# A change to a kernel

A Trainium2 kernel in raw Bass. Each change is traced through the code before it is run; then its result is given, and at the end why.

## The inputs

From the reference program:

~~~python
D_MODEL = 1024
BATCH = 1
SEQ = 512
DEPTH = 2
DEC_BATCH = 8
DEC_SEQ = 1
PAST_LEN = 2048
PAGE_SIZE = 128
PLE_DIM = 256
N_MIXERS = 2
N_A = (DEPTH + 1) // 2
N_B = DEPTH // 2
EPS = 1e-6
ML_HEADS = 4
ML_DV = D_MODEL // ML_HEADS
ML_DK = ML_DV // 2
ML_CHUNK = 64
ML_HK = ML_HEADS * ML_DK
ML_IN = 2 * ML_HK + 2 * D_MODEL + 2 * ML_HEADS
FORGET_BIAS = 3.0
SW_HEADS = 16
SW_KV_HEADS = 4
SW_HD = D_MODEL // SW_HEADS
SW_GROUP = SW_HEADS // SW_KV_HEADS
WINDOW = 128
SW_BLOCK = WINDOW
SW_IN = (SW_HEADS + 2 * SW_KV_HEADS) * SW_HD
ROPE_THETA = 10000.0
D_FF = 2816
CONV_W = 3
kernel_name = "hybrid_mlstm_swa_convffn_decode_step"
_drawn_inputs = setup_inputs
def setup_inputs(seed: int = 0) -> dict:
    key = jax.random.key(seed)
    ks = iter(jax.random.split(key, 32))
    def nrm(shape, scale=1.0):
        return jax.random.normal(next(ks), shape, jnp.float32) * scale
    nbuf = min(WINDOW, PAST_LEN)
    D = D_MODEL
    return {
        "x_prompt": nrm((BATCH, SEQ, D)),
        "x_sample": nrm((DEC_BATCH, DEC_SEQ, D)),
        "p_prompt": nrm((DEPTH, BATCH, SEQ, PLE_DIM)),
        "p_sample": nrm((DEPTH, DEC_BATCH, DEC_SEQ, PLE_DIM)),
        "state_mlstm_C": nrm((N_A, DEC_BATCH, ML_HEADS, ML_DK, ML_DV)),
        "state_mlstm_n": nrm((N_A, DEC_BATCH, ML_HEADS, ML_DK)),
        "state_mlstm_m": nrm((N_A, DEC_BATCH, ML_HEADS)),
        "cache_swa_k": nrm((N_B, DEC_BATCH, nbuf, SW_KV_HEADS, SW_HD)),
        "cache_swa_v": nrm((N_B, DEC_BATCH, nbuf, SW_KV_HEADS, SW_HD)),
        "state_conv": nrm((DEPTH, DEC_BATCH, CONV_W - 1, 2 * D_FF)),
        "g_pre_mix": 1.0 + nrm((DEPTH, D), 0.02),
        "g_post_mix": 1.0 + nrm((DEPTH, D), 0.02),
        "g_pre_ffn": 1.0 + nrm((DEPTH, D), 0.02),
        "g_post_ffn": 1.0 + nrm((DEPTH, D), 0.02),
        "g_ple": 1.0 + nrm((DEPTH, D), 0.02),
        "ml_w_in": nrm((N_A, D, ML_IN), D ** -0.5),
        "ml_b_gate": nrm((N_A, 2 * ML_HEADS), 0.1) + jnp.repeat(jnp.array([0.0, FORGET_BIAS], jnp.float32), ML_HEADS),
        "ml_w_out": nrm((N_A, D, D), D ** -0.5),
        "sw_w_in": nrm((N_B, D, SW_IN), D ** -0.5),
        "sw_sinks": nrm((N_B, SW_HEADS), 0.5),
        "sw_w_out": nrm((N_B, SW_HEADS * SW_HD, D), (SW_HEADS * SW_HD) ** -0.5),
        "ffn_w_up": nrm((DEPTH, D, 2 * D_FF), D ** -0.5),
        "ffn_conv_w": nrm((DEPTH, CONV_W, 2 * D_FF), CONV_W ** -0.5),
        "ffn_conv_b": nrm((DEPTH, 2 * D_FF), 0.02),
        "ffn_w_down": nrm((DEPTH, D_FF, D), D_FF ** -0.5),
        "ple_w_proj": nrm((DEPTH, PLE_DIM, D), PLE_DIM ** -0.5),
        "ple_w_gate": nrm((DEPTH, D, D), D ** -0.5),
    }
def setup_inputs(seed=0):
    import zlib
    import numpy as np
    out = dict(_drawn_inputs(seed))
    spreads = {}
    factors = {'g_post_ffn': 3.377, 'g_ple': 200.0, 'sw_sinks': 8.0}
    for name, (base, spread) in spreads.items():
        noise = np.random.default_rng([zlib.crc32(name.encode()), seed]).standard_normal(out[name].shape)
        drawn = base * np.exp(spread * noise) if base else spread * noise
        out[name] = __import__('jax').numpy.asarray(drawn.astype(out[name].dtype))
    for name, factor in factors.items():
        out[name] = (out[name] * factor).astype(out[name].dtype)
    return out
~~~

## The kernel

This version passes the check below. Parts that the changes do not touch are left out, as marked.

~~~python
from contextlib import ExitStack
import concourse.bass as bass
from concourse import mybir
F32 = mybir.dt.float32
F32R = mybir.dt.float32r
BF16 = mybir.dt.bfloat16
ALU = mybir.AluOpType
ACT = mybir.ActivationFunctionType
AXX = mybir.AxisListType.X
P = 128
D = 1024
KT = D // P
SEQ, DEC = 512, 8
T = SEQ + DEC
HT = T // 2
NL = 2
# ... lines 17 to 19 left out
NB = SEQ // P
# ... lines 21 to 25 left out
FT = 22
UP = 2 * FT
DKH = FT // 2
EKT = 2
KMAX = DKH
# ... lines 31 to 36 left out
SPLIT = 3
# ... lines 38 to 45 left out
NRING, NEXTRA = 3, 5
# ... lines 47 to 71 left out
        _last[_slot] = _c
        _c += 1
READ0, YREAD0, ACC0, SUM, MA0 = {}, {}, {}, {}, {}
_r = _y = _a = _n = _m = 0
# ... lines 76 to 84 stand in the diff
        _m += SPLIT
    if _s == "qkv":
        _a += 1 + KT
    for _h in (0, 1) if _s in ("mout", "sout", "down0", "down1") else (0,) if _s == "qkv" else ():
        _n += 1
        SUM[_s, _h] = _n
XSET = {"kv": 0, "mout": KT, "up0": 2 * KT, "ple0": 4 * KT, "qkv": 6 * KT, "sout": 7 * KT, "up1": 7 * KT + 4 * NB + 1,
        "ple1": 9 * KT + 4 * NB + 1}
SQ0 = {"kv": 0, "up0": KT, "ple0": 3 * KT, "up1": 5 * KT, "ple1": 7 * KT}
ADD0 = {"mout": 0, "down0": 2 * KT, "sout": 4 * KT, "down1": 6 * KT}
# ... lines 95 to 101 stand in the diff
C_SEL = 5 * P
C_THREE = C_SEL + NH * P
C_EYE = C_THREE + DEC
C_ALL = C_EYE + DEC * DEC
SSTEP = 40
STOK = 32 * (NH - 1) + DEC
class Chain:
    def __init__(self, eng, sem):
        self.eng, self.sem, self.n = eng, sem, 0
    def did(self, ins):
        ins.then_inc(self.sem, 1)
        self.n += 1
    def link(self, ins):
        self.did(ins)
        self.eng.wait_ge(self.sem, self.n)
def build(nc, g):
    with ExitStack() as ctx:
        def at(name, shape, offset, dt=F32):
            return nc.alloc_sbuf_tensor_at(name, shape, dt, offset=offset)
        def size(shape, width=4):
# ... lines 122 to 133 left out
        def sem(name):
            return ctx.enter_context(nc.semaphore(name))
# ... lines 136 to 143 left out
        blocks = [KMAX] * NRING + [KT] * NEXTRA
# ... lines 145 to 153 left out
        cg = sb("cg", [P, T])
        cv = sb("cv", [P, T])
        rotated = at("rotated", [P, 2, T], sb.top)
        sq = sb("sq", [P, 2, T])
        acc = sb("acc", [P, T])
        rstd = sb("rstd", [P, T])
# ... lines 160 to 171 left out
        ones = const[:, C_ONES:C_ONES + P]
# ... lines 173 to 179 left out
        sg = [u[:, r, 2:2 + T] for r in range(2)] + [gate_more[:, r, :] for r in range(2)]
# ... lines 181 to 199 left out
        squares_ple = at("squares_ple", [P, 3 * KT // 2, HT], arena)
# ... lines 201 to 285 left out
        sums = psum("sums", [P, 2, 512])
# ... lines 287 to 290 left out
        s_x_tile = [sem(f"x_tile_in{k}") for k in range(3)]
        s_x_mid, s_const_rest = sem("x_middle_in"), sem("const_rest_in")
        s_wg0, s_wg, s_gpart, s_gsum, s_gread = (sem("gate_weights_zero"),
# ... lines 294 to 300 stand in the diff
        s_mm, s_read = sem("chunk_done"), sem("tile_read")
        s_eps, s_h = sem("eps_set"), sem("embedding_added")
        s_xh, s_xr, s_sq, s_squ = sem("x_high"), sem("x_ready"), sem("squared"), sem("squares_summed")
        s_acc, s_ss, s_root, s_rootp = sem("acc_done"), sem("sum_ready"), sem("root_ready"), sem("pre_root_ready")
        s_yr, s_dve, s_act = sem("y_read"), sem("dve_step"), sem("act_step")
# ... lines 306 to 349 left out
        def tokens(q):
            return slice(q * HT, (q + 1) * HT)
# ... lines 352 to 371 left out
        def square(stage, q, k):
            if stage[:2] == "up":
                return squares_up[int(stage[2])][:, KT * q + k, :]
            if q == 0 and k < KT // 2:
                return sg[k // 2][:, tokens(k % 2)]
            return squares_ple[:, KT * q + k - KT // 2, :]
# ... lines 378 to 405 left out
        def turned(gi):
# ... lines 407 to 410 left out
        HALF = KT // 2 * P
# ... lines 412 to 516 left out
        def _(pool):
# ... lines 518 to 594 left out
            for layer in range(NL):
                up, down, ple = f"up{layer}", f"down{layer}", f"ple{layer}"
# ... lines 597 to 614 left out
                if layer == 0:
                    pool.wait_ge(s_mm, CHUNK0["ple0"] + 1 + NEXTRA)
                    nc.gpsimd.memset(qpad[:], 0.0).then_inc(s_qz, 1)
                    for dst, src in ((sinks[:], g.sinks), (cos_t[:], g.cos_t), (sin_t[:], g.sin_t)):
                        pool.dma_start(dst, src).then_inc(s_swc, 16)
# ... lines 620 to 627 left out
                    pool.wait_ge(s_ss, SUM["qkv", 0])
                    nc.gpsimd.memset(acc[:], 0.0).then_inc(s_acc, 1)
# ... lines 630 to 635 left out
        def _(act):
            chain = Chain(act, s_act)
            def high(stage, k):
# ... lines 639 to 641 left out
                nc.scalar.activation(wH[j][:, 0:n], raw[j][:, 0:n], ACT.Copy).then_inc(s_high, 1)
# ... lines 643 to 645 left out
            def root(stage, q, dst):
                act.wait_ge(s_ss, SUM[stage, q])
                nc.scalar.activation(dst[:, tokens(q)], sums[:, q, 0:HT], ACT.Sqrt, bias=eps[:, 0:1],
                                     scale=1.0 / D).then_inc(s_root, 1)
# ... lines 650 to 659 stand in the diff
                                     scale=gains[:, layer, norm, k:k + 1]).then_inc(s_xh, 1)
                nc.scalar.activation(square(stage, q, k), h[:, k, tokens(q)], ACT.Square).then_inc(s_sq, 1)
            def y_unit(stage, y, c, q, layer, norm):
                if stage[:4] == "down":
# ... lines 664 to 675 left out
                if k >= 2:
                    act.wait_ge(s_acc, acc0 + k - 1)
                nc.scalar.activation(sq[:, k % 2, tokens(q)], src, ACT.Square).then_inc(s_yr, 1)
            def first_high(c, half):
                act.wait_ge(s_raw[c] if half else s_raw0[c], 16)
                part = slice(half * HALF, (half + 1) * HALF)
                nc.scalar.activation(wH[c][:, part], raw[c][:, part], ACT.Copy).then_inc(s_high if half else s_high0, 1)
# ... lines 683 to 687 left out
            for k in range(KT):
# ... lines 689 to 700 left out
                nc.scalar.activation(xH[:, k, :], h[:, k, :], ACT.Copy,
                                     scale=gains[:, 0, G_PRE_MIX, k:k + 1]).then_inc(s_xh, 1)
            for k in range(SQA):
                nc.scalar.activation(squares[:, k, :], h[:, k, :], ACT.Square).then_inc(s_sq, 1)
            high("kv", 2)
            act.wait_ge(s_part, 1)
            nc.scalar.activation(gpart[:], sums[:, 0, 0:HT], ACT.Copy).then_inc(s_gpart, 1)
            high("kv", 3)
            act.wait_ge(s_squ, KT)
            nc.scalar.activation(halves(rstd[:]), sums[:, :, 0:HT], ACT.Sqrt, bias=eps[:, 0:1],
                                 scale=1.0 / D).then_inc(s_root, 1)
# ... lines 712 to 746 left out
            def numerators(n):
                for b in range(NB):
                    if b % 2 == 0:
                        act.wait_ge(s_den, 2 * n + b // 2 + 1)
                    nc.scalar.activation(ytok[n % 2][:, b, :], num_bank(b)[:, 0:DV], ACT.Copy,
                                         scale=rden[:, NB * (n % 2) + b:NB * (n % 2) + b + 1]).then_inc(s_nr, 1)
# ... lines 753 to 755 left out
            def x_high(n):
                act.wait_ge(s_afin, n + 2)
                for k in (2 * n, 2 * n + 1):
                    nc.scalar.activation(xH[:, k, :], o_tile(k), ACT.Copy).then_inc(s_xh, 1)
# ... lines 760 to 779 left out
            def feed_forward(layer, mixer, y, beside):
                up, down, pw, ple = f"up{layer}", f"down{layer}", f"pw{layer}", f"ple{layer}"
# ... lines 782 to 806 left out
                y_unit(mixer, y, 5, 1, layer, G_POST_MIX)
                inputs(up, 7, 0, layer, G_PRE_FFN)
                y_unit(mixer, y, 6, 1, layer, G_POST_MIX)
                y_unit(mixer, y, 7, 1, layer, G_POST_MIX)
                root(mixer, 1, cg)
                pre_root(up, 0)
                for k in range(KT):
# ... lines 814 to 820 stand in the diff
                def hid_high(p):
                    act.wait_ge(s_gated, FT * layer + p + 1)
                    nc.scalar.activation(touch[:], eps[:], ACT.Copy)
                    nc.scalar.activation(hidH[:, p, :], cv[:], ACT.Copy).then_inc(s_hh, 1)
                for c in range(UP):
                    if c > SPLIT:
                        high(*ahead(up, c + 2))
                    r, dst = c % 2, (cg, cv)[c % 2]
                    if r:
                        act.wait_ge(s_cc, UP * layer + c)
                        nc.scalar.activation(cg[:], cg[:], ACT.Silu).then_inc(s_silu, 1)
# ... lines 832 to 836 left out
                    nc.scalar.activation(dst[:], u[:, r, 2:], ACT.Identity, bias=taps[:, r, 3:4],
                                         scale=taps[:, r, 2:3]).then_inc(s_ca, 1)
                hid_high(FT - 1)
                for c in range(COUNT[down] - 2):
                    high(down, c + 2)
                    if c == 4:
                        act.wait_ge(s_p, 16 * (layer + 1))
                        nc.scalar.activation(pH[:], pin[:], ACT.Copy).then_inc(s_ph, 1)
                    if c % 2:
                        k = c // 2
                        act.wait_ge(s_mm, CHUNK0[down] + c + 1)
                        src = bank(down, k)[:, :, 0:HT]
                        nc.scalar.activation(halves(y_down[:, k, :]), src, ACT.Copy,
                                             scale=gains[:, layer, G_POST_FFN, k:k + 1])
                        if k >= 2:
                            act.wait_ge(s_acc, ACC0[down] + k)
                        nc.scalar.activation(halves(sq[:, k % 2, :]), src, ACT.Square).then_inc(s_yr, 1)
                high(pw, 0)
                load_sqrt()
                def p_copy(j):
                    for q in range(2):
# ... lines 858 to 861 left out
                        nc.scalar.activation(pwo[:, j, tokens(q)], p_bank(j)[:, q, 0:HT], ACT.Copy).then_inc(s_pwr, 1)
                def ple_input(k, q):
                    inputs(ple, k, q, layer, G_PLE)
                y_unit(down, y_down, KT - 1, 0, layer, G_POST_FFN)
                root(down, 0, cg)
                for k in range(3):
                    ple_input(k, 0)
                high(pw, 1)
# ... lines 870 to 877 stand in the diff
                ple_input(6, 0)
                p_copy(3)
                ple_input(7, 0)
                high(ple, 0)
                p_copy(4)
# ... lines 883 to 902 stand in the diff
                    act.wait_ge(s_read, READ0[ple] + c + 1)
                    nc.scalar.activation(sg[c % 4], sg[c % 4], ACT.Sigmoid).then_inc(s_sig, 1)
                def last_sigmoid():
                    for i, piece in enumerate(PIECES):
                        act.wait_ge(s_read, READ0[ple] + KT + i)
                        nc.scalar.activation(sg[3][:, piece], sg[3][:, piece], ACT.Sigmoid).then_inc(s_sig, 1)
                def next_high(c):
                    if layer + 1 < NL:
                        act.wait_ge(s_h, KT * layer + c + 1)
                        nc.scalar.activation(pxH[:, c, :], h[:, c, :], ACT.Copy,
                                             scale=gains[:, layer + 1, G_PRE_MIX, c:c + 1]).then_inc(s_xh, 1)
                        if c >= 2:
                            act.wait_ge(s_acc, ACC0["qkv"] + c)
                        nc.scalar.activation(sq[:, c % 2, :], h[:, c, :], ACT.Square).then_inc(s_psq, 1)
# ... lines 917 to 980 left out
            for c in range(COUNT["qkv"]):
# ... lines 982 to 991 left out
                if c == 0:
                    act.wait_ge(s_ss, SUM["qkv", 0])
                    nc.scalar.activation(halves(rstd[:]), sums[:, :, 0:HT], ACT.Sqrt, bias=eps[:, 0:1],
                                         scale=1.0 / D).then_inc(s_root, 1)
# ... lines 996 to 1009 left out
        def _(pe):
# ... lines 1011 to 1037 left out
            def free_after(stage, k0):
                r = READ0[stage]
                if stage == "kv":
                    if k0 == SPLIT:
                        pe.wait_ge(s_gread, 1)
                    else:
                        pe.wait_ge(s_read, r + (k0 - 3 if k0 < SPLIT + 3 else k0 - 1))
                elif stage[:2] == "up" or stage[:3] == "ple":
# ... lines 1046 to 1082 stand in the diff
                    j = 2 * (k % 2) + q
                    mm = nc.tensor.matmul(sums[32 * j:32 * j + 32, 0, 0:HT], wg[:, k, :], h[:, k, tokens(q)],
                                          start=(k < 2), stop=(k >= KT - 2), skip_group_check=True)
                return mm
            def first_product(c, k, w, xpart, start=False):
                for q in range(2):
                    nc.tensor.matmul(bank("kv", c)[:, q, 0:HT], w[SLOT[c]][:, k * P:k * P + P], xpart[:, k, tokens(q)],
# ... lines 1090 to 1155 left out
            def memory_query(b):
                pe.wait_ge(s_cnew, b + 1)
                for n in range(NH):
                    mm = nc.tensor.matmul(sums[32 * n:32 * n + DEC, 1, 0:DV], qmask[:, b % 2, n, :],
                                          cring[:, b % 2, n, :], start=b == 0, stop=b == DEC - 1,
                                          skip_group_check=True)
# ... lines 1162 to 1250 left out
            def mixer_units(stage, q, between):
                for k0 in range(KT):
# ... lines 1253 to 1259 left out
                    if n >= 4:
                        pe.wait_ge(s_yr, YREAD0[stage] + n - 3)
# ... lines 1262 to 1278 left out
            def first_half(stage, c, freed, between=lambda k: None):
                weights_ready(CHUNK0[stage] + c)
                pe.wait_ge(*freed)
                out = bank(stage, c)[:, 0, 0:HT]
                for k in range(KT):
                    if c == 0:
                        pe.wait_ge(s_xr, XSET[stage] + k + 1)
                    mm = half_product(CHUNK0[stage] + c, k, X, k, 0, out, k == 0, k == KT - 1)
                    between(k)
                mm.then_inc(s_ma, 1)
            def second_half(stage, c, k0, k1):
                out = bank(stage, c)[:, 1, 0:HT]
                for k in range(k0, k1):
                    if c == 0:
                        pe.wait_ge(s_xr, XSET[stage] + KT + k + 1)
                    mm = half_product(CHUNK0[stage] + c, k, X, k, 1, out, k == 0, k == KT - 1)
                if k1 == KT:
                    mm.then_inc(s_mm, 1)
# ... lines 1297 to 1303 left out
            def feed_forward(layer, mixer, beside):
                up, down, pw, ple = f"up{layer}", f"down{layer}", f"pw{layer}", f"ple{layer}"
                mixer_units(mixer, 0, beside)
                def between(c, k):
                    if (c, k) == (0, 4):
# ... lines 1309 to 1329 stand in the diff
                d0, hid = CHUNK0[down], (hidH, hidL)
                for k0 in range(KT - 1):
                    for part in range(2):
                        c = d0 + 2 * k0 + part
                        if k0 == 0:
                            pe.wait_ge(s_hid, FT * layer + (part + 1) * DKH)
                        weights_ready(c)
                        if part == 0:
                            if k0 < 2:
                                pe.wait_ge(s_read, READ0[up] + UP - 1 + k0)
                            else:
                                pe.wait_ge(s_yr, YREAD0[down] + k0 - 1)
# ... lines 1342 to 1345 left out
                pe.wait_ge(s_yr, YREAD0[down] + KT - 2)
                for q in range(2):
                    out = bank(down, KT - 1)[:, q, 0:HT]
                    for part in range(2):
# ... lines 1350 to 1352 left out
                        for k in range(DKH):
                            mm = half_product(c, k, hid, part * DKH + k, q, out, k == 0 and part == 0,
                                              k == DKH - 1 and part == 1)
                            if q == 1 and part == 0 and k == 4:
                                y_sum(down, 0)
# ... lines 1358 to 1361 left out
                pe.wait_ge(s_pr, layer + 1)
                for j in range(KT):
                    c, jj = CHUNK0[pw] + j // 4, j % 4
                    if jj == 0:
                        weights_ready(c)
                    for q in range(2):
                        if j >= 2:
                            pe.wait_ge(s_pwr, 2 * KT * layer + 2 * (j - 2) + q + 1)
# ... lines 1370 to 1395 stand in the diff
                        chunk(ple, c, X)
                    else:
                        last_chunk(ple)
            feed_forward(0, "mout", lambda c: None)
            def turn_values():
                pe.wait_ge(s_read, READ0["qkv"] + 2)
                pe.wait_ge(s_side, KT)
                pe.wait_ge(s_root, ROOT["qkv", 0])
# ... lines 1404 to 1410 left out
            def window_scores(gi):
# ... lines 1412 to 1422 left out
                for e in range(2):
                    for half in range(2):
# ... lines 1425 to 1428 left out
                        nc.tensor.matmul(banks[half][:, e, at0 + 2 * HD - HD * m + k0:at0 + 3 * HD], queries[r, gp, m * P:m * P + P],
                                         qk[r, gp // 2, k0:HD * m + HD], start=e == 0, stop=False,
                                         skip_group_check=True)
# ... lines 1432 to 1504 left out
            def first_chunks():
                def tiles(c, k0, k1):
# ... lines 1507 to 1521 left out
                mm.then_inc(s_ss, 1)
# ... lines 1523 to 1572 left out
        def _(dve):
            chain = Chain(dve, s_dve)
            def low(stage, k):
                c = CHUNK0[stage] + k
                j, n = SLOT[c], depth(c) * P
# ... lines 1578 to 1594 stand in the diff
                nc.vector.scalar_tensor_tensor(out=xL[:, k, tokens(q)], in0=h[:, k, tokens(q)],
                                               scalar=gains[:, layer, norm, k:k + 1],
                                               in1=xH[:, k, tokens(q)].bitcast(F32), op0=ALU.mult, op1=ALU.subtract
                                               ).then_inc(s_xr, 1)
# ... lines 1599 to 1627 left out
            def add_unit(stage, c, q):
                dve.wait_ge(s_yr, YREAD0[stage] + KT * q + c + 1)
                dve.wait_ge(s_acc, ACC0[stage] + 1 + KT * q + c)
                nc.vector.tensor_tensor(acc[:, tokens(q)], acc[:, tokens(q)], sq[:, c % 2, tokens(q)], ALU.add
                                        ).then_inc(s_acc, 1)
            def clear_acc():
                nc.vector.memset(acc[:], 0.0).then_inc(s_acc, 1)
            def first_low(c, half):
                dve.wait_ge(s_high if half else s_high0, c + 1)
                part = slice(half * HALF, (half + 1) * HALF)
# ... lines 1638 to 1654 left out
            for k in range(SQA, KT):
                nc.vector.tensor_tensor(squares[:, k, :], h[:, k, :], h[:, k, :], ALU.mult).then_inc(s_sq, 1)
            dve.wait_ge(s_sq, KT)
            chain.did(nc.vector.tensor_tensor(squares[:, 0:4, :], squares[:, 0:4, :], squares[:, 4:8, :], ALU.add))
            low("kv", 2)
            dve.wait_ge(s_dve, chain.n)
# ... lines 1661 to 1667 stand in the diff
                    dve.wait_ge(s_gsum, 1)
                    nc.vector.scalar_tensor_tensor(out=halves(cg[0:GROWS, :]), in0=sums[0:GROWS, :, 0:HT], scalar=1.0,
                                                   in1=halves(rstd[0:GROWS, :]), op0=ALU.mult, op1=ALU.mult
# ... lines 1671 to 1673 left out
                    chain.did(nc.vector.tensor_scalar(ig, cg[0:NH, :], gbias[0:NH, 0:1], None, ALU.add))
                    chain.link(nc.vector.tensor_scalar(fg, cg[GATE2:GATE2 + NH, :],
# ... lines 1676 to 1698 left out
            def turn_blocks(group, n0, n1):
                for n in range(n0, n1):
                    a, b = divmod(n, 4)
                    rows, features = slice(32 * b, 32 * b + 32), slice(32 * a, 32 * a + 32)
                    if group == 0:
                        dst = ktok[rows, :, :, features].rearrange("p j n f -> p n j f")
                        src = kvq[features, 0:NH, 0:SEQ].rearrange("p n (j b t) -> p b n j t", b=4, t=32)[:, b]
                    else:
                        i, m = 4 * group, 2 * (group - 1)
                        dst = vtok[rows, :, m:m + 2, 0:2 * P].rearrange("p j n (h a f) -> p a n h j f", h=2, f=32)[:, a]
# ... lines 1709 to 1712 left out
            def rows_to_columns(out, rows):
                blocks = rows.rearrange("p (j b t) -> p j b t", b=4, t=32)
# ... lines 1715 to 1865 left out
            def sample_outputs():
# ... lines 1867 to 1872 left out
                dve.wait_ge(s_dve, chain.n)
# ... lines 1874 to 1896 left out
            def feed_forward(layer, mixer, y, beside):
                up, down, pw, ple = f"up{layer}", f"down{layer}", f"pw{layer}", f"ple{layer}"
                for c in range(KT):
# ... lines 1900 to 1902 left out
                    if c < KT - 1:
                        add_unit(mixer, c, 0)
                dve.wait_ge(s_cw, 32 * (layer + 1))
                for j in range(CW - 1):
                    chain.did(nc.vector.tensor_tensor(prev[:, :, j, :], prev[:, :, j, :],
                                                      convw[:, :, j:j + 1].to_broadcast([P, UP, DEC]), ALU.mult))
                dve.wait_ge(s_dve, chain.n)
# ... lines 1910 to 1916 stand in the diff
                step(2, 0)
                add_unit(mixer, 1, 1)
                step(3, 0)
                step(4, 0)
                add_unit(mixer, 2, 1)
                low(up, 0)
                step(5, 0)
                add_unit(mixer, 3, 1)
                step(6, 0)
                low(up, 1)
                step(7, 0)
                add_unit(mixer, 4, 1)
                step(8, 0)
                step(9, 0)
# ... lines 1931 to 1941 stand in the diff
                low(up, 3)
                pre_one_over(up, 1)
                def read_up(c):
# ... lines 1945 to 1948 left out
                def conv(c):
                    r, dst = c % 2, (cg, cv)[c % 2]
# ... lines 1951 to 1954 left out
                    nc.vector.scalar_tensor_tensor(out=dst[:, 0:SEQ], in0=ur[:, 1:SEQ + 1], scalar=taps[:, r, 1:2],
                                                   in1=dst[:, 0:SEQ], op0=ALU.mult, op1=ALU.add).then_inc(s_c1, 1)
# ... lines 1957 to 1959 left out
                    nc.vector.scalar_tensor_tensor(out=dst[:, 0:SEQ], in0=ur[:, 0:SEQ], scalar=taps[:, r, 0:1],
                                                   in1=dst[:, 0:SEQ], op0=ALU.mult, op1=ALU.add).then_inc(s_cc, 1)
                    if r:
                        dve.wait_ge(s_silu, FT * layer + c // 2 + 1)
                        dve.wait_ge(s_cc, UP * layer + c + 1)
                        nc.vector.tensor_tensor(cv[:], cg[:], cv[:], ALU.mult).then_inc(s_gated, 1)
# ... lines 1966 to 1979 left out
                for c in range(COUNT[down] - 2):
# ... lines 1981 to 1984 left out
                    if c % 2:
                        k = c // 2
                        dve.wait_ge(s_yr, YREAD0[down] + k + 1)
                        dve.wait_ge(s_acc, ACC0[down] + k + 1)
                        nc.vector.tensor_tensor(acc[:], acc[:], sq[:, k % 2, :], ALU.add).then_inc(s_acc, 1)
                low(pw, 0)
                dve.wait_ge(s_yr, YREAD0[down] + KT)
                dve.wait_ge(s_acc, ACC0[down] + KT)
# ... lines 1993 to 2011 stand in the diff
                pre_one_over(ple, 1)
                for c in range(2):
                    gate_read(c)
                low(ple, 4)
                gate_read(2)
                low(ple, 5)
# ... lines 2018 to 2020 left out
                def embed_square(c):
                    dve.wait_ge(s_psq, c + 1)
                    dve.wait_ge(s_acc, ACC0["qkv"] + c + 1)
                    nc.vector.tensor_tensor(acc[:], acc[:], sq[:, c % 2, :], ALU.add).then_inc(s_acc, 1)
                def gated_sum(c):
# ... lines 2026 to 2029 left out
                    nc.vector.tensor_tensor(cv[:], sg[c % 4], pwo[:, c, :], ALU.mult).then_inc(s_side, 1)
                    dve.wait_ge(s_side, KT * layer + c + 1)
                    nc.vector.tensor_tensor(h[:, c, :], h[:, c, :], cv[:], ALU.add).then_inc(s_h, 1)
# ... lines 2033 to 2040 left out
                def last_chunk():
                    n, c = KT * (layer + 1), KT - 1
                    def read(i):
                        piece, q = PIECES[i], int(i > 0)
                        from0 = slice(piece.start - HT * q, piece.stop - HT * q)
                        if i == 0:
                            dve.wait_ge(s_ma, MA0[ple] + SPLIT + 1)
# ... lines 2048 to 2051 left out
                    def gate(i):
                        piece = PIECES[i]
                        dve.wait_ge(s_sig, n + i)
                        nc.vector.tensor_tensor(cv[:, piece], sg[3][:, piece], pwo[:, c, piece], ALU.mult).then_inc(s_side, 1)
                    def add(i):
                        piece = PIECES[i]
                        dve.wait_ge(s_side, n + i)
                        nc.vector.tensor_tensor(h[:, c, piece], h[:, c, piece], cv[:, piece], ALU.add).then_inc(s_h, 1)
# ... lines 2060 to 2221 left out
                    dve.wait_ge(s_xh, XSET["sout"] + 4 * NB + 1)
                    nc.vector.tensor_tensor(xL[:, :, SEQ:T], att[:, :, SEQ:T], xH[:, :, SEQ:T].bitcast(F32), ALU.subtract
                                            ).then_inc(s_xr, 1)
# ... lines 2225 to 2231 stand in the diff
                if c == 2:
                    turned_values()
                g = c + 1 - FIRST
# ... lines 2235 to 2296 left out
    half = HD // 2
# ... lines 2298 to 2302 left out
def kernel(**inputs):
# ... lines 2304 to 2310 left out
    both = lambda x, y: _features(np, np.concatenate([x, y], axis=0))
    hk = NH * P
    gates = 2 * hk + 2 * D + np.arange(2 * NH)
    kv = seq(hk, NH) + seq(2 * hk, KT)
# ... lines 2315 to 2317 left out
    qkv = seq((NQ + NKV) * HD, 2) + seq(NQ * HD, 2) + list(qcols.reshape(KT, P))
# ... lines 2319 to 2326 left out
    for layer in range(NL):
# ... lines 2328 to 2382 left out
    rows = o["newrows"].reshape(NL, P, FT, 2, 2 + DEC).transpose(0, 4, 3, 2, 1).reshape(NL, 2 + DEC, UP * P)
# ... lines 2384 to 2395 left out
~~~

## The check

Each version is built for the chip and then run in the instruction-level simulator with its race detector on. The run must end, and the outputs must be finite and agree with the reference within bounds. A version can fail by a data race, a semaphore race, a deadlock, NaN or inf, wrong values, a read of memory that it has not written, or a refusal by the build. The simulator fills memory that was never written with NaN and refuses most reads of bytes that still belong to an earlier tile.

## Change 1, to the kernel above

~~~diff
--- before.py
+++ after.py
@@ -76,9 +76,9 @@
 for _s in ORDER:
     READ0[_s], YREAD0[_s], ACC0[_s], MA0[_s] = _r, _y, _a, _m
     if _s in ("mout", "sout"):
-        _y, _a, _m = _y + 2 * KT, _a + 2 * KT, _m + KT
+        _y, _a, _m = _y + 2 * KT, _a + 2 * KT + 1, _m + KT
     elif _s[:4] == "down":
-        _y, _a, _m = _y + KT + 1, _a + KT + 1, _m + 1
+        _y, _a, _m = _y + KT + 1, _a + KT + 2, _m + 1
     elif _s[:2] != "pw":
         _r += COUNT[_s]
     if _s[:2] == "up" or _s[:3] == "ple":
@@ -95,7 +95,7 @@
 ROOT = {("kv", 0): 1, ("mout", 0): 2, ("mout", 1): 3, ("down0", 0): 4, ("down0", 1): 5, ("qkv", 0): 6,
         ("sout", 0): 7, ("sout", 1): 8, ("down1", 0): 9, ("down1", 1): 10}
 PREROOT = {(s, q): 2 * i + q + 1 for i, s in enumerate(("up0", "ple0", "up1", "ple1")) for q in range(2)}
-GROUPED = {sq: n + 1 for n, sq in enumerate(sq for sq in PREROOT if sq[0][:2] != "up" or sq[1])}
+FOLDED = {sq: n + 1 for n, sq in enumerate(PREROOT)}
 POST = {"up0": "mout", "ple0": "down0", "up1": "sout", "ple1": "down1"}
 G_PRE_MIX, G_POST_MIX, G_PRE_FFN, G_POST_FFN, G_PLE = range(5)
 C_IDENT, C_ONES, C_CAUSAL, C_BAND = 0, P, 2 * P, 3 * P
@@ -294,7 +294,6 @@
                                                           sem("gate_weights_ready"), sem("gate_parts_read"),
                                                           sem("gate_rows"), sem("gate_rows_read"))
         s_part, s_sqadd = sem("gate_parts_done"), sem("squares_added")
-        s_psum, s_psumr = sem("pre_squares_by_group"), sem("pre_squares_by_group_read")
         s_fold = sem("pre_squares_added")
         s_raw0 = [sem(f"first_weights_in{c}") for c in range(2)]
         s_high0, s_low0 = sem("first_weights_high"), sem("first_weights_low")
@@ -650,10 +649,7 @@
             def pre_root(stage, q):
                 act.wait_ge(s_squ, KT + PREROOT[stage, q])
                 nc.scalar.activation(rstd[:, tokens(q)], sums[:, q, 0:HT], ACT.Sqrt, bias=eps[:, 0:1],
-                                     scale=1.0 / (32 * D if (stage, q) in GROUPED else D)).then_inc(s_rootp, 1)
-            def group_sums(stage, q):
-                act.wait_ge(s_psum, GROUPED[stage, q])
-                nc.scalar.activation(square(stage, q, 0), sums[:, q, 0:HT], ACT.Copy).then_inc(s_psumr, 1)
+                                     scale=1.0 / D).then_inc(s_rootp, 1)
             def inputs(stage, k, q, layer, norm):
                 act.wait_ge(s_added, ADD0[POST[stage]] + KT * q + k + 1)
                 nc.scalar.activation(xH[:, k, tokens(q)], h[:, k, tokens(q)], ACT.Copy,
@@ -814,7 +810,6 @@
                     inputs(up, k, 1, layer, G_PRE_FFN)
                     if k == 2:
                         high(up, 3)
-                group_sums(up, 1)
                 pre_root(up, 1)
                 high(up, 4)
                 high(up, 5)
@@ -870,8 +865,8 @@
                 y_unit(down, y_down, KT - 1, 1, layer, G_POST_FFN)
                 ple_input(3, 0)
                 p_copy(0)
+                ple_input(4, 0)
                 root(down, 1, cg)
-                ple_input(4, 0)
                 p_copy(1)
                 p_copy(2)
                 ple_input(5, 0)
@@ -883,20 +878,17 @@
                 p_copy(5)
                 high(ple, 1)
                 ple_input(0, 1)
-                group_sums(ple, 0)
                 p_copy(6)
                 high(ple, 2)
                 ple_input(1, 1)
                 p_copy(7)
-                ple_input(2, 1)
+                for k in range(2, KT - 1):
+                    ple_input(k, 1)
                 pre_root(ple, 0)
-                ple_input(3, 1)
-                for k in range(4, KT):
-                    ple_input(k, 1)
+                ple_input(KT - 1, 1)
                 high(ple, 3)
-                group_sums(ple, 1)
+                pre_root(ple, 1)
                 high(ple, 4)
-                pre_root(ple, 1)
                 for c in range(5, KT):
                     high(ple, c)
                 def sigmoid(c):
@@ -1046,37 +1038,18 @@
                     pe.wait_ge(s_read, r + (k0 - 2 if k0 < SPLIT + 2 else k0 - 1))
                 elif r + k0 >= 2:
                     pe.wait_ge(s_read, r + k0 - 1)
-            def square_group(stage, q, part):
-                pe.wait_ge(s_sq, SQ0[stage] + KT * q + 4 * part + 4)
-                if part == 0:
-                    pe.wait_ge(s_root, ROOT[POST[stage], q])
-                for j in range(4):
-                    mm = nc.tensor.matmul(sums[32 * j:32 * j + 32, q, 0:HT], ones[:, 0:32], square(stage, q, 4 * part + j),
-                                          start=(part == 0), stop=(part == 1), skip_group_check=True)
-                if part:
-                    mm.then_inc(s_psum, 1)
             def square_sum(stage, q):
-                if (stage, q) in GROUPED:
-                    pe.wait_ge(s_psumr, GROUPED[stage, q])
-                else:
-                    pe.wait_ge(s_root, ROOT[POST[stage], q])
-                    pe.wait_ge(s_fold, int(stage[2]) + 1)
+                pe.wait_ge(s_root, ROOT[POST[stage], q])
+                pe.wait_ge(s_fold, FOLDED[stage, q])
                 nc.tensor.matmul(sums[:, q, 0:HT], ones, square(stage, q, 0), start=True, stop=True).then_inc(s_squ, 1)
             def y_sum(stage, q):
-                whole = q == 0
-                n = KT if q == 0 or stage[:4] == "down" else 2 * KT - 1
+                n = KT + q if stage[:4] == "down" else KT + KT * q
                 pe.wait_ge(s_acc, ACC0[stage] + 1 + n)
                 if q == 0:
                     pe.wait_ge(s_root, ROOT[stage, 0] - 1)
                     if stage[:4] == "down":
                         pe.wait_ge(s_rootp, PREROOT["up" + stage[4], 1])
-                mm = nc.tensor.matmul(sums[:, q, 0:HT], ones, acc[:, tokens(q)], start=True, stop=whole)
-                if whole:
-                    mm.then_inc(s_ss, 1)
-                    return
-                pe.wait_ge(s_yr, YREAD0[stage] + (KT * (q + 1) if stage[:4] != "down" else KT + q))
-                nc.tensor.matmul(sums[:, q, 0:HT], ones, sq[:, (KT - 1) % 2, tokens(q)], start=False, stop=True
-                                 ).then_inc(s_ss, 1)
+                nc.tensor.matmul(sums[:, q, 0:HT], ones, acc[:, tokens(q)], start=True, stop=True).then_inc(s_ss, 1)
             X = (xH, xL)
             def gate_parts(k):
                 for q in range(2):
@@ -1309,21 +1282,19 @@
                         y_sum(mixer, 0)
                 mixer_units(mixer, 1, between)
                 y0 = YREAD0[mixer]
-                first_half(up, 0, (s_yr, y0 + (15 if layer else 13)),
-                           lambda k: y_sum(mixer, 1) if k == 1 else square_sum(up, 0) if k == 3 else None)
+                def norm_sums(k):
+                    if k == 3:
+                        y_sum(mixer, 1)
+                        square_sum(up, 0)
+                first_half(up, 0, (s_yr, y0 + (15 if layer else 13)), norm_sums)
                 first_half(up, 1, (s_yr, y0 + 15))
                 first_half(up, 2, (s_yr, y0 + 16))
-                for k in range(4):
+                for k in range(6):
                     for c in range(SPLIT):
                         second_half(up, c, k, k + 1)
-                square_group(up, 1, 0)
-                square_group(up, 1, 1)
-                for c in range(2):
-                    second_half(up, c, 4, 5)
                 square_sum(up, 1)
-                second_half(up, 2, 4, 5)
                 for c in range(SPLIT):
-                    second_half(up, c, 5, KT)
+                    second_half(up, c, 6, KT)
                 for c in range(SPLIT, UP):
                     free_after(up, c)
                     chunk(up, c, X)
@@ -1370,26 +1341,22 @@
                         for k in range(EKT):
                             mm = half_product(c, EKT * jj + k, (pH, pL), k, q, p_bank(j)[:, q, 0:HT], k == 0, k == EKT - 1)
                         mm.then_inc(s_mm if jj == 3 and q == 1 else s_pw, 1)
-                    if j == 0:
+                    if j == 1:
                         y_sum(down, 1)
-                    if j == 5:
-                        square_group(ple, 0, 0)
-                        square_group(ple, 0, 1)
                 yd = YREAD0[down]
-                square_sum(ple, 0)
                 first_half(ple, 0, (s_yr, yd + KT - 1))
                 first_half(ple, 1, (s_pwr, 2 * KT * (layer + 1)))
                 first_half(ple, 2, (s_pwr, 2 * KT * (layer + 1)))
-                for k in range(3):
+                second_half(ple, 0, 0, 1)
+                square_sum(ple, 0)
+                for c in range(1, SPLIT):
+                    second_half(ple, c, 0, 1)
+                for k in range(1, 6):
                     for c in range(SPLIT):
                         second_half(ple, c, k, k + 1)
-                square_group(ple, 1, 0)
-                square_group(ple, 1, 1)
-                for c in range(SPLIT):
-                    second_half(ple, c, 3, 4)
                 square_sum(ple, 1)
                 for c in range(SPLIT):
-                    second_half(ple, c, 4, KT)
+                    second_half(ple, c, 6, KT)
                 for c in range(SPLIT, KT):
                     free_after(ple, c)
                     if layer + 1 < NL or c < KT - 1:
@@ -1578,17 +1545,50 @@
                 dve.wait_ge(s_high, c + 1)
                 nc.vector.tensor_tensor(wL[j][:, 0:n], raw[j][:, 0:n], wH[j][:, 0:n].bitcast(F32),
                                         ALU.subtract).then_inc(s_low, 1)
-            def one_over(stage, q, dst):
+            def invert(rows, scratch):
+                blocks = rows.shape[-1] // 32
+                whole = 32 * blocks
+                blocked, turned = (t[:, 0:whole].rearrange("p (b t) -> p b t", t=32) for t in (rows, scratch))
+                column = turned[:, :, 0:1]
+                chain.did(nc.vector.transpose(turned, blocked))
+                chain.did(nc.vector.reciprocal(rows[:, whole:], rows[:, whole:]))
+                dve.wait_ge(s_dve, chain.n)
+                chain.link(nc.vector.reciprocal(column, column))
+                chain.link(nc.vector.transpose(blocked, column.to_broadcast([P, blocks, 32])))
+            def one_over(stage, q, dst, scratch):
                 dve.wait_ge(s_root, ROOT[stage, q])
-                chain.link(nc.vector.reciprocal(dst, dst))
+                invert(dst, scratch)
             def pre_one_over(stage, q):
                 dve.wait_ge(s_rootp, PREROOT[stage, q])
-                chain.link(nc.vector.reciprocal(rstd[:, tokens(q)], rstd[:, tokens(q)]))
-            def fold_squares(stage, q):
+                invert(rstd[:, tokens(q)], cg[:, tokens(q)])
+            def fold_squares(stage, q, between=lambda: None):
                 dve.wait_ge(s_sq, SQ0[stage] + KT * q + KT)
                 tiles = squares_up[int(stage[2])][:, KT * q:KT * q + KT, :]
                 for n in (4, 2):
                     chain.link(nc.vector.tensor_tensor(tiles[:, 0:n, :], tiles[:, 0:n, :], tiles[:, n:2 * n, :], ALU.add))
+                between()
+                nc.vector.tensor_tensor(tiles[:, 0, :], tiles[:, 0, :], tiles[:, 1, :], ALU.add).then_inc(s_fold, 1)
+            def fold_embedding_squares(stage, part):
+                half = KT // 4
+                tiles = square(stage, 0, 0), square(stage, 0, 1)
+                if part < 2:
+                    early, late = sg[part], squares_ple[:, half * part:half * part + half, :].rearrange("p k t -> p (k t)")
+                    dve.wait_ge(s_sq, SQ0[stage] + KT)
+                    chain.did(nc.vector.tensor_tensor(early, early, late, ALU.add))
+                    return
+                dve.wait_ge(s_dve, chain.n)
+                if part == 2:
+                    chain.did(nc.vector.tensor_tensor(sg[0], sg[0], sg[1], ALU.add))
+                else:
+                    nc.vector.tensor_tensor(tiles[0], tiles[0], tiles[1], ALU.add).then_inc(s_fold, 1)
+            def fold_late_squares(stage, part):
+                tiles = squares_ple[:, KT // 2:KT // 2 + KT, :]
+                dve.wait_ge(s_sq, SQ0[stage] + KT + (KT // 2 if part == 0 else KT))
+                if part == 0:
+                    chain.did(nc.vector.tensor_tensor(tiles[:, 0:2, :], tiles[:, 0:2, :], tiles[:, 2:4, :], ALU.add))
+                    return
+                chain.link(nc.vector.tensor_tensor(tiles[:, 4:6, :], tiles[:, 4:6, :], tiles[:, 6:8, :], ALU.add))
+                chain.link(nc.vector.tensor_tensor(tiles[:, 0:2, :], tiles[:, 0:2, :], tiles[:, 4:6, :], ALU.add))
                 nc.vector.tensor_tensor(tiles[:, 0, :], tiles[:, 0, :], tiles[:, 1, :], ALU.add).then_inc(s_fold, 1)
             def x_low(stage, k, q, layer, norm):
                 dve.wait_ge(s_xh, XSET[stage] + KT * q + k + 1)
@@ -1661,7 +1661,7 @@
             chain.link(nc.vector.tensor_tensor(squares[:, 0:2, :], squares[:, 0:2, :], squares[:, 2:4, :], ALU.add))
             nc.vector.tensor_tensor(squares[:, 0, :], squares[:, 0, :], squares[:, 1, :], ALU.add).then_inc(s_sqadd, 1)
             low("kv", 3)
-            one_over("kv", 0, rstd[:])
+            one_over("kv", 0, rstd[:], cg[:])
             fg, ig, ea = u[0:NH, 0, 0:T], cv[0:NH, :], u[0:NH, 1, 0:T]
             def kv_gates():
                     dve.wait_ge(s_rows0, 2)
@@ -1910,7 +1910,7 @@
                 chain.link(nc.vector.tensor_tensor(prev[:, :, 0, :], prev[:, :, 0, :], prev[:, :, 1, :], ALU.add))
                 add_unit(mixer, KT - 1, 0)
                 step = residual(mixer, up, y, layer, G_PRE_FFN)
-                one_over(mixer, 0, cg[:, tokens(0)])
+                one_over(mixer, 0, cg[:, tokens(0)], rstd[:, tokens(0)])
                 step(0, 0)
                 step(1, 0)
                 add_unit(mixer, 0, 1)
@@ -1931,11 +1931,12 @@
                 low(up, 2)
                 add_unit(mixer, 5, 1)
                 add_unit(mixer, 6, 1)
-                fold_squares(up, 0)
+                fold_squares(up, 0, lambda: add_unit(mixer, KT - 1, 1))
                 dve.wait_ge(s_pad, layer + 1)
-                one_over(mixer, 1, cg[:, tokens(1)])
+                one_over(mixer, 1, cg[:, tokens(1)], rstd[:, tokens(1)])
                 for k in range(KT + 2):
                     step(k, 1)
+                fold_squares(up, 1)
                 pre_one_over(up, 0)
                 for c in range(2):
                     first_read(up, c, u[:, c, 2:])
@@ -1993,19 +1994,29 @@
                 nc.vector.tensor_tensor(acc[:, tokens(0)], acc[:, tokens(0)], sq[:, (KT - 1) % 2, tokens(0)], ALU.add
                                         ).then_inc(s_acc, 1)
                 step = residual(down, ple, y_down, layer, G_PLE)
-                one_over(down, 0, cg[:, tokens(0)])
+                one_over(down, 0, cg[:, tokens(0)], rstd[:, tokens(0)])
                 for k in range(KT + 2):
                     step(k, 0)
+                    if k == 5:
+                        dve.wait_ge(s_yr, YREAD0[down] + KT + 1)
+                        dve.wait_ge(s_acc, ACC0[down] + KT + 1)
+                        nc.vector.tensor_tensor(acc[:, tokens(1)], acc[:, tokens(1)], sq[:, (KT - 1) % 2, tokens(1)], ALU.add
+                                                ).then_inc(s_acc, 1)
                     if k == 6:
                         low(pw, 1)
-                one_over(down, 1, cg[:, tokens(1)])
+                one_over(down, 1, cg[:, tokens(1)], rstd[:, tokens(1)])
                 for k in range(KT + 2):
                     step(k, 1)
-                    if k in (1, 3, 4):
-                        low(ple, {1: 0, 3: 1, 4: 2}[k])
+                    if k in (0, 2, 3):
+                        low(ple, {0: 0, 2: 1, 3: 2}[k])
+                    if 4 <= k < KT:
+                        fold_embedding_squares(ple, k - 4)
+                    if k == KT:
+                        fold_late_squares(ple, 0)
                 def gate_read(c):
                     (scaled_read if c > 1 else second_read)(ple, c, sg[c % 4])
                 pre_one_over(ple, 0)
+                fold_late_squares(ple, 1)
                 for c in range(2):
                     first_read(ple, c, sg[c])
                 low(ple, 3)
@@ -2225,7 +2236,7 @@
             for c in range(COUNT["qkv"]):
                 if c == 0:
                     low("qkv", 2)
-                    one_over("qkv", 0, rstd[:])
+                    one_over("qkv", 0, rstd[:], cg[:])
                 scaled_read("qkv", c, vs[:, c, :] if c < 2 else u[:, c % 2, 0:T], scale=QK_SCALE if c >= 4 else 1.0)
                 if 0 < c < COUNT["qkv"] - 1:
                     low(*ahead("qkv", c + 2))
~~~

### Trace

1. Hunks, in order.
 - Tables: `ACC0` advances by 2*KT+1 for mixers and KT+2 for downs. `FOLDED` replaces `GROUPED`.
 - Semaphores `s_psum` and `s_psumr` go.
 - ACT: `pre_root` always scales by 1/D, and `group_sums` goes. `ple_input(4, 0)` moves ahead of `root(down, 1, cg)`, and the `pre_root(ple, ·)` calls move.
 - PE: `square_group` goes, `square_sum` waits on `s_root` and `s_fold`, and `y_sum` is one matmul. The calls move in the up, pw and ple sections.
 - DVE: `invert` (32x32 transposes with a scratch buffer), `fold_embedding_squares`, `fold_late_squares`, a `between` hook in `fold_squares`, one extra last add into `acc` per stage, and `low(ple, 0..2)` earlier.

2. `s_acc` counts. A mixer has one clear, eight adds for q=0 and now eight for q=1 (the hook adds unit 7): 17 = 2*KT+1. A down has one clear, seven whole adds, one q=0 add and one new q=1 add: 10 = KT+2. `y_sum` waits ACC0+1+n: mixer 9 and 17, down 9 and 10. Each equals the count with the needed add included. The dropped `s_yr` wait is implied, because each last add waits for its own square: +16 for the mixer, KT+1 for down. The clears are partly left out; `y_sum` still signals `s_ss` after its only read of `acc`, so a clear gated on that sum remains ordered.

3. `s_fold` order. `PREROOT` enumerates up0 q0, q1, ple0 q0, q1, and so on, giving 1, 2, 3, 4. DVE issues `fold_squares(up, 0)`, `fold_squares(up, 1)`, embedding part 3 and late part 1 in that order. PE's `s_squ` order is the same, so KT + `PREROOT` agrees.

4. Do the folds sum the right tiles? For up q=1 the slice is 8:16 and `square(up, 1, 0)` is tile 8. For ple q=0, squares 0,1 are `sg[0]`, 2,3 are `sg[1]`, and 4..7 are `squares_ple` 0..3. Part 0 adds tiles 0:2 flattened to 520 columns to `sg[0]`, part 1 adds 2:4 to `sg[1]`, part 2 adds the two, part 3 adds the halves: eight squares in `square(ple, 0, 0)`. For ple q=1 the slice is 4:12: 0:2 += 2:4, 4:6 += 6:8, 0:2 += 4:6, 0 += 1, landing in `squares_ple[:, 4]`, which is `square(ple, 1, 0)`. The full ones matmul then sums once over partitions, so 1/D is correct without the factor 32.

5. DVE read-after-write. The Trainium skill's VectorE page says the drain does not make a same-engine read-after-write safe. Parts 2 and 3 wait `chain.n`, covering the preceding `chain.did`; the late part 1 links twice before its final add, and those links also cover part 0. In `fold_squares` both links finish before the hook, and the hook touches only `acc` and `sq`.

6. `invert` arithmetic. For 260 columns there are 8 blocks, 256 columns and a remainder of 4; for 520, 16 blocks and a remainder of 8. All rows carry the same sum, because ones writes 128 partitions. After the block transpose, partition t of each 32 holds value t in every column. The reciprocal of column 0 of each block, broadcast with step 0 and transposed, restores rows of reciprocals. The skill gives the DVE transpose as independent 32x32 blocks, SBUF to SBUF. The remainder reciprocal touches disjoint columns, and the wait covers both before the column is read. The scratch is fully written before its column is read.

7. Is each scratch free? `one_over(mixer, q)` writes `rstd[:, tokens(q)]`. ACT's `pre_root(up, q)` writes the same bytes only after `s_squ`, hence after `s_fold` for that q, which DVE issues after the linked `invert`. For down the same chain goes through folds 3 and 4. `pre_one_over(up, 1)` scribbles on `cg[:, tokens(1)]` after the two `first_read` calls. Could ACT already be writing `cg` for conv chunk 0? Its input `u[:, 0, 2:]` is whole only after the second-half read, which comes later on DVE as `read_up`. The exact ACT wait is left out. For kv and qkv, `cg` is taken before the reads that follow on DVE; no printed line has another user then.

8. Up-section liveness. ACT runs `inputs(up, 7, 0)`, y units 6 and 7, `root(mixer, 1)`, `pre_root(up, 0)`, inputs q=1, `pre_root(up, 1)`. DVE's fold 1 needs eight squares and, in the hook, y unit 7; both precede the root. PE at k=3 then has `s_acc` 17 and fold 1. `square_sum(up, 1)` after k=5 needs fold 2, which needs `inputs(up, 7, 1)`, behind `pre_root(up, 0)`. No cycle forms.

9. Pw section. After j=1, `y_sum(down, 1)` waits for DVE's add at k=5. If step(5, 0) contains `x_low` for tile 3, or even 4, ACT must already have issued that input. `ple_input(3, 0)` and now `ple_input(4, 0)` both stand before `root(down, 1, cg)`; `p_copy(0)` needs only j=0. `low(pw, 1)` at k=6 is needed from j=4, beyond that point. It goes through.

10. Ple section. `low(ple, 0)` at k=0 needs ACT past `ple_input(7, 0)` and `p_copy(3)`; the q=0 steps and PE supply both. `low(ple, 2)` at k=3 needs `ple_input(1, 1)`'s predecessors only: `ple_input(0, 1)` and `p_copy(6)`. `square_sum(ple, 0)` needs fold 3 at k=7. Steps through 7 add tile 6 and lower tile 5, given the KT+2 trips, and `ple_input` 2..6 all precede `pre_root(ple, 0)`. Step 9 needs `ple_input(7, 1)`, after that root, which no longer blocks. Fold 4 follows `pre_one_over(ple, 0)`; PE's `square_sum(ple, 1)` comes after k=5 and waits for that.

11. PSUM and reuse. `square_sum` writes `sums[:, q]` after `s_root` shows the post-norm root has read it. `y_sum(down, 0)` waits `s_rootp` for up q=1, releasing both halves. `first_read(ple, 0, sg[0])` overwrites folded squares only after `s_rootp`, which follows PE's read.

12. Forecast: no fault is found. The riskiest new access is the borrowed `cg` and `rstd`; the fold-to-`s_squ`-to-`pre_root` chain closes the `rstd` case, and DVE order before `read_up` closes the `cg` case as far as printed. The residual doubt is a left-out user of `cg` or a builder rule on a broadcast transpose input.

Verdict before the run: it passes the check (chance of passing: 80 in 100).

### Result

The version failed with a data race.

~~~text
PsumBankConflict: PSUM bank conflict (core 0): Activation READ(tile0) and the earlier PE WRITE(tile0) both use PSUM bank 1, partitions 0-31, and nothing orders them: the earlier instruction is PE instruction #4881 and engine Activation is only synchronized with PE instructions through #4862.
Prior Instruction I-7731 :  PE Matmult out=[dt.float32@tile0_set+512:[[1024, 128], [1, 260]]] in=[dt.float32r@pH_78_set+260:[[1040, 128], [1, 260]], dt.float32r@wH0_52_set+256:[[1408, 128], [1, 128]]] start_tensor_calc=True stop_tensor_calc=False tile_size=(128, 128) tile_position=(0, 0) 
Current Instruction I-1505 : ACT Activation wait:S[chunk_done]>=92 out=[dt.float32@y_down_81_set+3900:[[4160, 128], [1, 260]]] in=[dt.float32@tile0_set+512:[[1024, 128], [1, 260]], 0, dt.float32@front_71_set+31:[[216, 128], [1, 1]], 0] func=ActivationFunctionType.Copy 
~~~

## Trying a fix

ACT's Copy reads bank 1 of `tile0` and writes `y_down` at 3900 = 7*520 + 260, so it is `y_unit(down, y_down, KT - 1, 1, ...)`. Its wait, `chunk_done` 92, covers PE only through #4862. The earlier write, PE #4881, takes `pH` at 260 and weight column 256: tile 2, hence jj = 1, k = 0, q = 1. `j = 1` waits for no `s_pwr`. Before the change, `y_sum(down, 1)` stood after `j == 0` and waited for `s_yr` at KT+1, which also held `j = 1` off this bank. The change dropped that wait and moved the call behind `j == 1`. Step 2 proved the sum's input only. The repair must make `j = 1` wait for the read; `y_sum` can then keep its new place. For the mixer, `first_half(up, 2, ...)` still waits for `y0 + 16`.

~~~diff
--- before.py
+++ after.py
@@ -1339,4 +1339,6 @@
                         if j >= 2:
                             pe.wait_ge(s_pwr, 2 * KT * layer + 2 * (j - 2) + q + 1)
+                        elif j == 1:
+                            pe.wait_ge(s_yr, YREAD0[down] + KT + 1)
                         for k in range(EKT):
                             mm = half_product(c, EKT * jj + k, (pH, pL), k, q, p_bank(j)[:, q, 0:HT], k == 0, k == EKT - 1)
~~~

The ninth `s_yr` increment of a down stage comes from unit 7's q = 1 Square, which follows the Copy on ACT, so both reads precede the write. No count changes. ACT reaches that unit after `ple_input` 0 to 2 and `high(pw, 1)`, none of which needs `j = 1`, so no cycle should form; the kernel before the change waited for the same count after `j = 0`. What remains is a second fault hidden behind this one, in the folds or borrowed scratch. Chance of passing: 77 in 100.

The patched version passed the check.

The run confirms that PE lacked the wait before `j = 1`; the patched version was not run on a chip. The patch cures the fault and keeps `y_sum(down, 1)` after `j == 1`. It holds q = 0 as well as q = 1, so it gives up the overlap of `j = 1`, q = 0 with ACT's last reads, as the kernel before the change did. Reading column 256 as tile 2 rests on the left-out `half_product`.

## Why change 1 failed

The Trainium skill's PSUM page gives the rule: guard PSUM by bank and quadrant, with a wait between the engines. For j < 2 the pw loop has no `s_pwr` wait, so the place of `y_sum(down, 1)` was what protected `j = 1`. The new `s_acc` wait still implies ACT's read, but only after `j = 1` has been written.

A chip is exposed too: by the same page the hardware neither arbitrates nor stalls, and a late Copy and Square would read the pw product. Not run on a chip.

The trace in hindsight. Step 11 headed itself "PSUM and reuse" but covered only `sums` and `sg`; no step asked which read frees `p_bank(0)` and `p_bank(1)`. Step 2 was right that the dropped `s_yr` wait is implied by `s_acc`, but treated the wait as serving only the sum. Step 9 tested the move to `if j == 1:` for deadlock alone, not for what the old place held back.

The printed waits pointed to it, though the definitions of `bank` and `p_bank` are left out. Down tiles likely alternate over two tiles (`YREAD0[down] + k0 - 1`). `first_half(ple, 0, ...)` waits for down tile 6, while `first_half(ple, 1, ...)` and `first_half(ple, 2, ...)` wait for all `s_pwr`. So pw likely uses two tiles, one of them that of down tile 7, and among the printed waits only that of the `y_sum` between j=0 and j=1 covered its q=1 read. Step 12's forecast is false: there was a fault, and it was not in the borrowed `cg` and `rstd` that the step names as the riskiest access. The other counts recheck: `s_acc` 17 and 10, `s_fold` 1 to 4 in layer 0 and 5 to 8 in layer 1, and the patched version, which leaves them as they are, passes.

To carry over. When a wait is dropped, or a call that contains waits is moved past another instruction, list every buffer those waits were protecting, not only the one the call itself reads, and look for another wait before each later instruction that they held back.
